# A change to a kernel

A Trainium2 kernel in raw Bass. Each change is traced through the code before it is run; then its result is given, and at the end why.

## The inputs

From the reference program:

~~~python
D_MODEL = 1024
BATCH = 1
SEQ = 256
DEPTH = 2
CTX_LEN = 256
GRID_W = 64
N_MOD = 9
D_FF = 2816
NORM_EPS = 1e-6
RWKV_HEAD = 64
D_RWKV = 3 * D_MODEL // 4
RWKV_HEADS = D_RWKV // RWKV_HEAD
DECAY_RANK = 64
ICLR_RANK = 64
GATE_RANK = 128
DECAY_SCALE = 0.606531
GN_EPS = 64e-5
D_FOURIER = D_MODEL // 4
FOURIER_GROUPS = 4
FOURIER_GROUP = D_FOURIER // FOURIER_GROUPS
D_A_IN = 3 * D_RWKV + DECAY_RANK + ICLR_RANK + GATE_RANK
D_EVEN_IN = D_A_IN + D_FOURIER
D_MIX_EVEN = D_RWKV + D_FOURIER
D_CONV = 3 * D_MODEL // 4
CONV_WIDTH = 31
POOL_WIDTHS = (2, 4, 8, 16)
D_POOL = D_MODEL // 4
POOL_GROUP = D_POOL // len(POOL_WIDTHS)
D_ODD_IN = 2 * D_CONV + D_POOL
D_MIX_ODD = D_CONV + D_POOL
HEAD_DIM = 64
ATTN_GROUPS = ((128, 1), (512, 4), (2048, 16))
N_GROUPS = len(ATTN_GROUPS)
HEADS_PER_GROUP = 6
N_ATTN_HEADS = N_GROUPS * HEADS_PER_GROUP
ATTN_WIDTH = N_ATTN_HEADS * HEAD_DIM
ATTN_OUT_WIDTH = HEADS_PER_GROUP * HEAD_DIM
NUM_BUCKETS = 32
MAX_DISTANCE = 2048
def setup_inputs(seed=0):
    out = dict(first_inputs(seed))
    for name, value in second_inputs(seed + 1).items():
        if name != "x":
            out[name + "_2"] = value
    return out
def setup_inputs(seed=0):
    import zlib
    import numpy as np
    out = dict(_drawn_inputs(seed))
    spreads = {}
    factors = {'ctx': 3.959,
     'c_ctx': 5.756,
     'e_k_k': 7.526,
     'e_gn_w': 7.342,
     'e_gn_b': 28.0,
     'o_conv_b': 8.0,
     'o_cnorm_g': 6.131,
     'o_pool_scale': 4.365,
     'rel_bias_2': 8.0,
     'b_in_2': 8.0}
    for name, (base, spread) in spreads.items():
        noise = np.random.default_rng([zlib.crc32(name.encode()), seed]).standard_normal(out[name].shape)
        drawn = base * np.exp(spread * noise) if base else spread * noise
        out[name] = __import__('jax').numpy.asarray(drawn.astype(out[name].dtype))
    for name, factor in factors.items():
        out[name] = (out[name] * factor).astype(out[name].dtype)
    return out
~~~

## The kernel

This version passes the check below. Parts that the changes do not touch are left out, as marked.

~~~python
from contextlib import ExitStack, contextmanager
import numpy as np
import concourse.bass as bass
from concourse import mybir
F32 = mybir.dt.float32
ALU = mybir.AluOpType
ACT = mybir.ActivationFunctionType
AX_X = mybir.AxisListType.X
P = 128
D = 1024
KD = D // P
SEQ = 256
DFF = 2816
KF = DFF // P
RW = 768
KR = RW // P
NMOD = 9
DS = 0.606531
GN_EPS = 64e-5
CONVW = 31
# ... lines 21 to 23 left out
E_IN_PAIRS = (10, 9, 0, 1, 2, 3, 4, 5, 6, 7, 8)
# ... lines 25 to 29 left out
RING = 4
SLOT = 2048
DOWN_SLOT = 11 * P
STREAM = []
ADA_TILES = 72
# ... lines 35 to 38 left out
ADA_ORDER = tuple(range(KD, 2 * KD)) + tuple(range(KD)) + tuple(range(2 * KD, 2 * ADA_TILES))
# ... lines 40 to 45 left out
SEVEN = ("f2_0", "f1_1", "f2_1", "fx_0", "fx_1")
# ... lines 47 to 68 left out
    table, slot, group = {}, 0, 0
# ... lines 70 to 72 left out
        st.first, st.group = slot, group
        table[name] = st
        slot, group = slot + slots, group + slots // per_group
    return table
ST = place_stages()
VEC = {}
# ... lines 79 to 90 left out
    def step(self, name):
        engine = name.split(".")[0]
        assert name not in self.found, name
        self.count[engine] = self.count.get(engine, 0) + 1
        self.found[name] = [self.count[engine], 0]
        if engine in self.open:
            self.open[engine].append(name)
        return self.sems[engine], 1
    def past(self, name, i=0):
        if self.known is None:
            return self.sems[name.split(".")[0]], 1
        at, per = self.known[name]
        return self.sems[name.split(".")[0]], (at + per * i if per else at)
# ... lines 104 to 118 left out
        self.pos = (st.first + j) % RING
        self.turn = (st.first + j) // RING + i
        g = j // st.per_group
        self.group = st.group + g + (RING // st.per_group) * i
        self.par = (st.group + g) % 2
# ... lines 124 to 126 left out
        self.item = g + (RING // st.per_group) * i
def program(nc, A, known):
    S = Steps(known)
    step, past = S.step, S.past
    with ExitStack() as ctx:
# ... lines 132 to 135 left out
        ring = sb("ring", RING, SLOT)
# ... lines 137 to 139 left out
        mod = sb("mod", 2, NMOD, KD, 2)
        gain = sb("gain", 2, 3, KD, 2)
# ... lines 142 to 145 left out
        rs = sb("rs", 2, SEQ)
        bias_step = sb("bias_step", 66)
        cond_k = sb("cond_k", KD, 2)
        sg = sb("sg", 2, 2 * SEQ)
        arena_floats = 36500
        arena = sb("arena", arena_floats)
        ps = ctx.enter_context(nc.psum_tensor("ps", [P, 8, 512], F32))
        cursor = [0]
        def take(*shape):
            n = int(np.prod(shape))
            ap = arena[:, cursor[0]:cursor[0] + n]
            cursor[0] += n
            assert cursor[0] <= arena_floats, (cursor[0], shape)
            letters = "abcde"[:len(shape)]
            if len(shape) > 1:
                ap = ap.rearrange(f"p ({' '.join(letters)}) -> p {' '.join(letters)}",
                                  **dict(zip(letters[1:], shape[1:])))
            return ap
        def V(name, k=0, n=1):
            at = VEC[name][0]
            if isinstance(k, int):
                return vec[:, at + k:at + k + n]
            return vec[:, bass.ds(k + at, n)]
# ... lines 169 to 174 left out
        landed = [sem(f"slot{k}_landed") for k in range(RING)]
        slots_used = sem("slots_used")
        psum_free = sem("psum_free")
# ... lines 178 to 186 left out
        brow_in = sem("brow_in")
        out_done = sem("out_done")
        def slots(eng, engine, name, peel=False):
# ... lines 190 to 208 left out
        def slots_flat(name):
            st = ST[name]
            for j in range(st.slots):
                s = Slot(st, 0, 0)
                s.i, s.l, s.n, s.key = 0, j, st.first + j, f"{name}_u{j}"
                s.pos, s.turn = (st.first + j) % RING, (st.first + j) // RING
                g = j // st.per_group
                s.group, s.par, s.item = st.group + g, (st.group + g) % 2, g
                s.opens, s.half = j % st.per_group == 0, j % st.per_group
                s.closes = s.half == st.per_group - 1
                yield s
        def hidden_tile(l):
            return l // 2 + 11 * (l % 2)
        def pairs_of(s, name):
            return (4, 0) if name.endswith("_gu") else (min(4, 11 - 4 * s.half), 4 * s.half)
# ... lines 224 to 230 stand in the diff
        def squares_of(name):
            return (y[:, 0:2], 1) if name == "n1" else (squares.unsqueeze(1), 2)
        JOINED = ("rp", "out")
        PROJECTIONS = {"qk_a": (0, 0), "v_a": (9, None), "qk_r": (14, 18), "v_r": (22, None), "g_r": (30, 34), "gate": (38, 50), "rp": (46, None), "out": (54, None)}
        def stage_of(name):
# ... lines 236 to 242 stand in the diff
        def projection_sums(s, name):
            return (late_sums if name[0] == "g" or stage_of(name)[0] in JOINED else early_sums)[:, s.n % 2]
        def projection_quads(s, name):
            return (late_quads if name[0] == "g" else early_quads)[:, s.n % 2]
# ... lines 247 to 252 left out
        def released(name):
            return ST[name].group + 2
# ... lines 255 to 272 left out
        cursor[0] = big_at
# ... lines 274 to 300 left out
        cursor[0] = 0
        u_pad = take(KR, SEQ + CONVW - 1)
# ... lines 303 to 305 left out
        sig_b = take(2, SEQ)
# ... lines 307 to 312 left out
        CONV_DVE = KR - CONV_PE
        cursor[0] = arena_floats - CONV_PE * CONVW * P
        taps = take(CONV_PE * CONVW, P)
        hid = arena[:, 0:KF * 512].rearrange("p (k s t) -> p k s t", k=KF, s=2)
        hid1 = arena[:, 0:KF * SEQ].rearrange("p (k s t) -> p k s t", k=KF, s=1)
        cursor[0] = KF * SEQ
        hid_sums = take(4, KF // 2, P)
        in_sums = take(4, 4, P)
# ... lines 321 to 326 stand in the diff
        wide_sums = take(2, 4, 512)
# ... lines 328 to 331 left out
        cursor[0] = 0
        qk_a = take(18, SEQ)
        v_a = take(2, 1280)
        qk_r = take(16, SEQ)
        v_r = take(2, 2048)
# ... lines 337 to 342 stand in the diff
        pt_sb = take(6, P)
# ... lines 344 to 346 left out
        cursor[0] = scratch_at
# ... lines 348 to 351 left out
        cursor[0] = 15360
        early_sums, early_quads, row_steps, ret_steps = take(2, 4, 512), take(2, 4, P), take(5, P), take(8, P)
        cursor[0] = 0
        late_sums, late_quads = take(2, 4, 512), take(2, 4, P)
        late_rot_a, late_rot_b = take(2, SEQ), take(2, SEQ)
        cursor[0] = 7168
        ret_sums = take(4, 8, P)
        mix_sums = take(4, 4, P)
        cursor[0] = 5120
# ... lines 361 to 400 left out
        def landed_by(name, s):
            return 16 * (s.turn + 1)
# ... lines 403 to 426 left out
        def _(pool):
# ... lines 428 to 476 left out
            def two_taps():
                i = 2 * taps_made[0]
                if i < CONV_PE * CONVW:
                    at = VEC["conv_w"][0] + CONV_DVE * CONVW + i
# ... lines 481 to 485 left out
            for name in ("f2_0", "f1_1"):
                for s, stage in seven_slots(name):
                    if s.l > 3:
                        pool.wait_ge(landed[s.pos], landed_by(stage, s))
                        two_taps()
            pool.wait_ge(psum_free, released("o_in"))
            pool.dma_start(pool_params, A["pool_params"]).then_inc(pool_in, 16)
            pool.wait_ge(psum_free, released("f2_1_gu"))
            pool.dma_start(rope, A["rope"]).then_inc(two_in, 16)
            pool.dma_start(decay, A["decay"]).then_inc(two_in, 16)
            pool.dma_start(sc_sb[0:32, 0, 0:512], A["onehot"]).then_inc(two_in, 16)
# ... lines 497 to 504 stand in the diff
                    nc.gpsimd.tensor_tensor(o_sq[:, 0:2], o_sq[:, 0:2], o_sq[:, 2:4], ALU.add) \
# ... lines 506 to 509 left out
                pool.wait_ge(psum_free, released(f"out{l}"))
# ... lines 511 to 519 stand in the diff
                    if s.opens:
# ... lines 521 to 527 stand in the diff
                                out, rhs_ = tile_of(s, m), x(k + kts * s.half)
                            else:
                                out, rhs_ = seg2(2 * s.par + m), x(k + kts * s.half)
                            last = mm(out, w, rhs_, start=(k == 0 and s.opens), stop=(k == kts - 1 and s.closes))
                    last.then_inc(slots_used, 1)
                    if behind and s.closes:
                        behind(s.item)
            def linear_tok(name, x):
                for s in slots(pe, "pe", name):
                    pe.wait_ge(landed[s.pos], landed_by(name, s))
                    pe.wait_ge(psum_free, s.group + 1)
# ... lines 539 to 549 left out
            def idle_products(n):
                for _ in range(n):
                    mm(ps[:, 7, 0:P], ones[:], blk[:], start=True, stop=True)
            def sums_behind(name, segs=1):
                sq, tiles = squares_of(name)
                groups = KD // tiles
                def group(g):
                    pe.wait_ge(*past(f"act.{name}_sq{g}"))
                    for k in range(tiles * g, tiles * g + tiles):
# ... lines 559 to 571 stand in the diff
                    for k in (2 * g, 2 * g + 1):
                        last = mm(ps[:, 4, 0:SEQ], ones[:], h[:, 0, k], start=(k == 0), stop=(k == KD - 1))
                    if g == 3:
                        last.then_inc(*step(f"pe.{name}_mean"))
                def behind(g):
# ... lines 577 to 581 left out
            def variance(name):
# ... lines 583 to 587 left out
                idle_products(12)
            REGION = {1: 0, 2: 1, 6: 2, 7: 3, 4: 4, 5: 5, 3: 6}
# ... lines 590 to 595 stand in the diff
                    sums = hid_sums if down else in_sums
                    early, late = slice(0, P), slice(P, SEQ)
                    weights = {1: quarter(s, 0), 2: quarter(s, 1), 4: quarter(s, 3), 5: w_sums[:, s.pos, 0],
# ... lines 599 to 602 left out
                    pe.wait_ge(landed[s.pos], landed_by(stage, s))
                    if s.opens:
                        pe.wait_ge(psum_free, s.group + 1)
                    if down and s.group == ST[stage].group:
                        pe.wait_ge(*past(f"dve.{name}_hid{base + pairs - 1}"))
# ... lines 608 to 619 stand in the diff
                                      skip_group_check=True)
                        if down and s.closes and number == 6:
                            last.then_inc(*step(f"pe.{s.key}_{number}"))
                    last.then_inc(slots_used, 1)
# ... lines 624 to 626 left out
            y1 = lambda k: y[:, 0, k, :]
# ... lines 628 to 984 left out
            for p in range(-1, UNITS + 2):
# ... lines 986 to 999 left out
                    halves_t(p)
# ... lines 1001 to 1012 stand in the diff
                for k in range(CONVW):
                    last = mm(ps[:, CONV_BANKS[n], 0:SEQ], taps[:, n * CONVW + k], u_pad[:, CONV_DVE + n, k:k + SEQ],
# ... lines 1015 to 1020 left out
            pe.wait_ge(psum_free, released("o_out"))
# ... lines 1022 to 1030 left out
                              start=(g % 2 == 0), stop=(g % 2 == 1))
# ... lines 1032 to 1044 stand in the diff
                    early, late = slice(0, P), slice(P, SEQ)
                    weights = {1: quarter(s, 0), 2: quarter(s, 1), 4: quarter(s, 3), 5: sums[:, 0], 6: sums[:, 1],
# ... lines 1047 to 1050 left out
                    for number in numbers:
                        if number == 1:
                            pe.wait_ge(landed[s.pos], landed_by(name, s))
# ... lines 1054 to 1063 stand in the diff
                                      start=(j == 0 and number in (1, 5)), stop=(j == 3), skip_group_check=True)
                    if numbers[-1] == 4:
                        last.then_inc(slots_used, 1)
# ... lines 1067 to 1123 left out
                def ret_out(hd):
                    pe.wait_ge(*past(f"dve.st{l}_{hd}"))
                    pe.wait_ge(*past(f"act.v_cen{l}_{hd}"))
                    if hd == 0:
                        pe.wait_ge(psum_free, released(f"g_r{l}"))
# ... lines 1129 to 1134 left out
                def ret_var(hd):
                    pe.wait_ge(*past(f"pool.osq_quarter{l}_{hd}"))
                    mm(ps[:, 7, SEQ:2 * SEQ], ones[:], o_sq[:, 0], start=True, stop=True) \
# ... lines 1138 to 1143 stand in the diff
                    s, name = with_attention[i // 2]
# ... lines 1145 to 1174 left out
                for s, name in joined_slots(l):
# ... lines 1176 to 1199 left out
                    last.then_inc(slots_used, 1)
# ... lines 1201 to 1206 left out
        def _(act):
            f = nc.scalar.activation
            def square(name, g, segs=1):
                sq, tiles = squares_of(name)
# ... lines 1211 to 1216 stand in the diff
                    .then_inc(*step(f"act.{name}_std"))
                for k in range(KD):
                    if name == "n0" and k == 0:
                        act.wait_ge(*past("pe.shifts"))
                        f(shift_rows[0:2], ps[0:2, 6:8, :].rearrange("p a b -> p (a b)"), ACT.Copy).then_inc(*step("act.shifts"))
                        act.wait_ge(*past("dve.n0_shift"))
                    act.wait_ge(*past(f"dve.{name}_y{k}"))
                    if final:
                        last = f(h[:, 0, k], y[:, 0, k], ACT.Copy)
                    else:
                        for sgm in range(segs):
                            last = f(y[:, sgm, k], y[:, sgm, k], ACT.Identity,
                                     bias=mod[:, l, 3 * idx, k, sgm:sgm + 1])
                    last.then_inc(*step(f"act.{name}_y{k}"))
            def seven(name, normed=None):
                for s, stage in seven_slots(name):
                    if stage.endswith("_gu"):
                        act.wait_ge(slots_used, s.n + 1)
                    elif s.closes:
# ... lines 1236 to 1244 stand in the diff
                            .then_inc(*step(f"act.{s.key}"))
# ... lines 1246 to 1248 left out
            f(cond, cond, ACT.Silu).then_inc(*step("act.cond"))
            act.wait_ge(vec_in, 16)
            f(cond_k[:].rearrange("p a b -> p (a b)"), V("cond", 0, 2 * KD), ACT.Silu).then_inc(*step("act.cond_k"))
            act.wait_ge(x_in, 16)
            act.wait_ge(psum_free, released("f1_0_gu"))
# ... lines 1254 to 1380 left out
            for p in range(-1, UNITS + 2):
                for lev in range(1, LEVELS + 1):
# ... lines 1383 to 1391 left out
                    if lev == 5:
                        rhs_copy(p - 1, 3)
# ... lines 1394 to 1407 stand in the diff
                act.wait_ge(*past(f"dve.conv{k}_{CONVW - 1}"))
# ... lines 1409 to 1411 left out
            for n in range(CONV_PE):
# ... lines 1413 to 1416 left out
                f(u_sq[:, k], ps[:, CONV_BANKS[n], 0:SEQ], ACT.Square, bias=V("conv_b", k)).then_inc(*step(f"act.cn_sq{k}"))
# ... lines 1418 to 1420 left out
            f(rs[:, 0], ps[:, 4, 0:SEQ], ACT.Sqrt, bias=V("eps6"), scale=1.0 / RW).then_inc(*step("act.cn_std"))
            act.wait_ge(*past("pe.pool"))
            f(p_ch[0:64].rearrange("p a b -> p (a b)"), ps[0:64, 5:7, :].rearrange("p a b -> p (a b)"), ACT.Copy) \
# ... lines 1424 to 1431 stand in the diff
            act.wait_ge(*past("dve.dist_bias"))
            act.dma_start(A["scratch"], dist_bias[0:18].unsqueeze(1).to_broadcast([18, P, 512])).then_inc(bias_out, 16)
            for l in range(2):
# ... lines 1435 to 1441 left out
                def weights_copy(n):
                    act.wait_ge(*past(f"pe.pt{l}_{n}"))
                    nb = 3 * (QT[n][1] + 1)
                    f(pt_sb.rearrange("p a b -> p (a b)")[:, 0:nb * P],
                      ps[:, 5:7, :].rearrange("p a b -> p (a b)")[:, SEQ:SEQ + nb * P], ACT.Copy).then_inc(*step(f"act.pt{l}_{n}"))
                def values_copy(n):
# ... lines 1448 to 1450 left out
                    f(y_a[rows, hd // 2, qt * P:(qt + 1) * P], ps[rows, 7, n % 2 * P:(n % 2 + 1) * P], ACT.Copy) \
                        .then_inc(*step(f"act.ya{l}_{n}"))
                def first_product(s, name):
# ... lines 1454 to 1460 stand in the diff
                    act.dma_start(strip, strips).then_inc(strips_in, 16)
                qk_r_slots = list(slots_flat(f"qk_r{l}"))
# ... lines 1463 to 1473 left out
                def center_values(hd):
                    cols = slice(512 * hd, 512 * hd + 512)
                    act.wait_ge(psum_free, ST[f"v_r{l}"].group + 2 * hd + 4)
                    for mt in range(2):
                        at = 2 * hd + mt
# ... lines 1479 to 1481 left out
                    pair = slice(2 * hd, 2 * hd + 2)
# ... lines 1483 to 1532 left out
        def _(v):
            tt, ts, stt = nc.vector.tensor_tensor, nc.vector.tensor_scalar, nc.vector.scalar_tensor_tensor
            links = [0]
            def link(ins):
                links[0] += 1
# ... lines 1538 to 1546 stand in the diff
                for k in range(KD):
                    for sgm in range(segs):
                        last = stt(y[:, sgm, k], h[:, sgm, k], gains(k, sgm), rs[:, sgm], ALU.mult, ALU.mult)
                    last.then_inc(*step(f"dve.{name}_y{k}"))
                    if k == 2 and behind_first:
                        behind_first()
            def projection_sum(s, name, part):
                both, less, own, rest = (projection_sums(s, name)[:, i] for i in range(4))
                if part == 0:
                    v.wait_ge(landed[s.pos], landed_by(name, s))
                    tt(both, quarter(s, 2), quarter(s, 3), ALU.add).then_inc(*step(f"dve.both_{s.key}"))
# ... lines 1558 to 1564 left out
            def projection_slots(l):
                return [(s, f"{n}{l}") for n in PROJECTIONS if n not in JOINED for s in slots_flat(f"{n}{l}")]
            def whole_sum(s, name):
                for part in range(3):
                    projection_sum(s, name, part)
            def weight_sums(s, stage):
                n = pairs_of(s, stage)[0]
                v.wait_ge(landed[s.pos], landed_by(stage, s))
                both, less, own, rest = (w_sums[:, s.pos, i, 0:n * P] for i in range(4))
                tt(both, quarter(s, 2, n), quarter(s, 3, n), ALU.add).then_inc(*step(f"dve.both_{s.key}"))
                tt(own, quarter(s, 0, n), quarter(s, 2, n), ALU.subtract)
                v.wait_ge(*past(f"dve.both_{s.key}"))
                tt(less, both, quarter(s, 0, n), ALU.subtract).then_inc(*step(f"dve.less_{s.key}"))
            def last_sum(s, stage):
                n = pairs_of(s, stage)[0]
                less, rest = (w_sums[:, s.pos, i, 0:n * P] for i in (1, 3))
                v.wait_ge(*past(f"dve.less_{s.key}"))
                tt(rest, quarter(s, 1, n), less, ALU.subtract).then_inc(weights_summed, 1)
            def first_weight_sums(name, which=slice(0, 2)):
                for s, stage in seven_slots(name)[which]:
                    weight_sums(s, stage)
                    last_sum(s, stage)
# ... lines 1587 to 1596 left out
            def joined_tiles(s, used, closing, between=(), quad=None):
# ... lines 1598 to 1610 left out
                tt(quad[:, 3], quad[:, 6], banks[:, 6], ALU.add).then_inc(*step(f"dve.{s.key}_gate"))
# ... lines 1612 to 1624 stand in the diff
                    j = s.l // 2
                    near, far = hid1[:, j, 0], hid1[:, j + 11, 0]
                    if n == 0:
                        v.wait_ge(*past(f"dve.{s.key}_hid"))
# ... lines 1629 to 1637 left out
                for n, (s, stage) in enumerate(todo):
                    ahead = todo[n + 2] if n + 2 < len(todo) else None
                    if s in gu:
                        before = gu[s.l - 1] if s.l else None
                        ends_pair = before is not None and before.l % 2 == 1
                        def first(before=before, ends_pair=ends_pair, ahead=ahead):
# ... lines 1644 to 1646 left out
                            last_sum(*ahead)
# ... lines 1648 to 1653 stand in the diff
                            for part in range(3):
                                pair_sums(s, part)
                        continue
                    if ahead is not None:
# ... lines 1658 to 1675 stand in the diff
                        v.wait_ge(slots_used, s.n + 1)
                    for m in range(tiles):
                        k = tiles * s.item + m
                        for sgm in range(segs):
                            at = (3 * l + which) * 2 * KD
                            hv = h[:, sgm, bass.ds(k, 1), :].rearrange("p a b -> p (a b)")
                            assert segs == 1
# ... lines 1683 to 1690 stand in the diff
                        k = 2 * item + m
                        last = stt(h[:, 0, k], tiles[:, m], gate[:, l, which, k, 0:1], h[:, 0, k], ALU.mult, ALU.add)
                    last.then_inc(psum_free, 1)
                return finish
            def scaled_sum(item, tiles):
                hv = h[:, 0, 2 * item:2 * item + 2, :]
                stt(hv, hv, ALPHA, tiles, ALU.mult, ALU.add).then_inc(psum_free, 1)
# ... lines 1698 to 2043 left out
            for p in range(-1, UNITS + 2):
# ... lines 2045 to 2074 left out
                    joined(p)
# ... lines 2076 to 2089 stand in the diff
            def conv_tap(k, i):
                if i == 0:
                    v.wait_ge(psum_free, ST["o_in"].group + k + 3)
                    ts(u_acc[:, k], u_pad[:, k, 0:SEQ], V("conv_w", CONVW * k), V("conv_b", k), ALU.mult, ALU.add) \
                        .then_inc(*step(f"dve.conv{k}_0"))
                else:
                    v.wait_ge(*past(f"dve.conv{k}_{i - 1}"))
                    stt(u_acc[:, k], u_pad[:, k, i:i + SEQ], V("conv_w", CONVW * k + i), u_acc[:, k], ALU.mult, ALU.add) \
                        .then_inc(*step(f"dve.conv{k}_{i}"))
# ... lines 2099 to 2104 stand in the diff
                    for k, i in taps_of_pairs[begun:begun + 14]:
# ... lines 2106 to 2109 left out
            for s in slots(v, "dve", "o_q"):
                v.wait_ge(slots_used, s.n + 1)
                nc.vector.tensor_copy(q_tok, tiles_of(s)).then_inc(psum_free, 1)
            v.wait_ge(*past("act.cn_std"))
            nc.vector.reciprocal(rs[:, 0], rs[:, 0]).then_inc(*step("dve.cn_rstd"))
# ... lines 2115 to 2121 left out
            for m in range(2):
                last = ts(y[:, 0, 6 + m], ps[:, 7, m * SEQ:(m + 1) * SEQ], V("pool_scale", m), None, ALU.mult)
# ... lines 2124 to 2131 stand in the diff
            def projection_out(s, name, ahead):
                base, l = stage_of(name)
                bank, quad = quarters_bank(s), projection_quads(s, name)
                if base in ("v_a", "v_r"):
                    at = 256 * s.l
                    values, row, steps = (v_a, at, row_steps) if base == "v_a" else (v_r, 1280 + at, ret_steps)
                    lo, hi, second = values[:, 0, at:at + P], values[:, 1, at:at + P], values[:, :, at + P:at + 2 * P]
                    v.wait_ge(slots_used, s.n + 1)
                    tt(quad[:, 3], bank[:, 0], brow[:, row:row + P], ALU.add).then_inc(*step(f"dve.{s.key}_one"))
                    v.wait_ge(*past(f"dve.{s.key}_one"))
                else:
                    tiles = DESTINATION[base]
# ... lines 2144 to 2181 left out
            for l in range(2):
                todo = projection_slots(l)
# ... lines 2184 to 2189 stand in the diff
                        tt(row_steps, rows[:, :, 1], rows[:, :, 0], ALU.subtract)
# ... lines 2191 to 2194 left out
                def score(n):
# ... lines 2196 to 2198 left out
                    src = ps[:, 4:6, :].rearrange("p a (g t) -> p (a g) t", t=SEQ)[:, 0:3, 0:width]
                    bias = strip.rearrange("p (g x) t -> p g x t", g=3)[:, :, hd, SEQ - width:]
# ... lines 2201 to 2368 left out
    pair = np.stack([np.stack([s < t, s <= t]), np.stack([s > t, s >= t])]).astype(float)
# ... lines 2370 to 2404 left out
    tiles = lambda a: np.ascontiguousarray(np.asarray(a, f).reshape(-1, P).T)
# ... lines 2406 to 2409 left out
        at = np.cumsum([0, 1152, 1152, 1152, 1024, 1024, 2048, 2048, 1024, 1024])
# ... lines 2411 to 2414 left out
    cols = np.asarray(x["ada_w"], f).transpose(0, 2, 1).reshape(2 * ADA_TILES, P, D)[list(ADA_ORDER)]
# ... lines 2416 to 2458 left out
        at, n = VEC[name]
# ... lines 2460 to 2464 left out
    put("final_g", tiles(x["final_g"]))
# ... lines 2466 to 2481 left out
        cols = slice(t * P, (t + 1) * P)
# ... lines 2483 to 2503 left out
    for _ in range(2):
# ... lines 2505 to 2509 left out
~~~

## The check

Each version is built for the chip and then run in the instruction-level simulator with its race detector on. The run must end, and the outputs must be finite and agree with the reference within bounds. A version can fail by a data race, a semaphore race, a deadlock, NaN or inf, wrong values, a read of memory that it has not written, or a refusal by the build. The simulator fills memory that was never written with NaN and refuses most reads of bytes that still belong to an earlier tile.

## Change 1, to the kernel above

~~~diff
--- before.py
+++ after.py
@@ -224,7 +224,18 @@
         def quarter(s, i, n=4):
             return ring[:, s.pos, 512 * i:512 * i + n * P]
         def summed_at(s, name):
-            return 34 * SEVEN.index(name.rsplit("_", 1)[0]) + (22 if name.endswith("_down") else 0) + s.l + 1
+            stage = name.rsplit("_", 1)[0]
+            raw_before = sum(n in RAW_NORM for n in SEVEN[:SEVEN.index(stage) + 1])
+            return 34 * SEVEN.index(stage) - raw_before + (22 if name.endswith("_down") else 0) + s.l + 1
+        RAW_NORM = {"f2_0": "n2", "f1_1": "n3", "f2_1": "n5"}
+        RAW_BY_DVE = {"n2": (2, 3), "n3": (3,), "n4": (3,), "n5": (3,), "n6": (3,)}
+        RAW_AT = {"n2": (0, 2), "n3": (1, 0), "n4": (1, 1), "n5": (1, 2)}
+        def raw_of(name):
+            return raw_final if name == "n6" else raw_tiles
+        def raw_gain(name, k):
+            return V("final_g", k) if name == "n6" else gain[:, RAW_AT[name][0], RAW_AT[name][1], k, 0:1]
+        def raw_ready(name, g):
+            return f"dve.{name}_raw{g}" if g in RAW_BY_DVE[name] else f"act.{name}_raw{g}"
         BEFORE = {"n1": "f1_0_down", "n2": "e_out", "n3": "f2_0_down", "n4": "f1_1_down", "n5": "o_out", "n6": "f2_1_down"}
         def updated(name, g):
             return ST[name].group + g + 3
@@ -236,7 +247,7 @@
             return name[:-1], int(name[-1])
         def projected_at(s, name):
             base, l = stage_of(name)
-            return 58 * l + PROJECTIONS[base][0] + s.l + 1
+            return 58 * l - 1 + PROJECTIONS[base][0] + s.l + 1
         def bias_at(s, name):
             base, l = stage_of(name)
             return 66 * l + PROJECTIONS[base][1] + 2 * s.l
@@ -321,6 +332,8 @@
         squares = in_sums.rearrange("p a b t -> p (a b t)").rearrange("p (k t) -> p k t", k=KD)
         w_sums = take(RING, 4, 512)
         quads = take(2, 8, P)
+        raw_tiles = take(KD, SEQ + 1)
+        raw_shift = take(2)
         ada_shifts = arena[:, 0:ADA_SHIFT * 2 * D].rearrange("p (n c d) -> p n c d", n=ADA_SHIFT, c=2)
         cursor[0] = KF * 512
         wide_in_sums = take(4, 4, SEQ)
@@ -337,6 +350,7 @@
         g_r = take(16, SEQ)
         gates = take(16, SEQ)
         brow = take(1280 + 2048)
+        raw_final = arena[:, cursor[0]:cursor[0] + KD * SEQ].rearrange("p (k t) -> p k t", k=KD)
         strip = take(18, SEQ)
         scratch_at = cursor[0]
         sc_sb = take(2, 3 * SEQ)
@@ -497,8 +511,7 @@
             pool.dma_start(sc_sb[0:32, 0, 512:530], A["rel_bias"]).then_inc(two_in, 16)
             pool.dma_start(sc_sb[0:18, 1, 0:512], A["distmask"]).then_inc(two_in, 16)
             for l in range(2):
-                if l:
-                    pool.wait_ge(psum_free, released("g_r0"))
+                pool.wait_ge(psum_free, released("g_r0") if l else ST["f2_1_gu"].group + 4)
                 pool.dma_start(brow, A["brow"][l:l + 1, :].to_broadcast([P, 3328])).then_inc(brow_in, 16)
                 for hd in range(RET_H):
                     pool.wait_ge(*past(f"act.osq{l}_{hd}"))
@@ -511,9 +524,13 @@
         @block.tensor
         def _(pe):
             mm = nc.tensor.matmul
-            def linear(name, x, n, kts=KD, tiles=2, ready=None, behind=None, half_ready=None):
+            def linear(name, x, n, kts=KD, tiles=2, ready=None, behind=None, half_ready=None, raw_first=None):
                 st = ST[name]
                 for s in (slots_flat(name) if ready or behind else slots(pe, "pe", name)):
+                    if raw_first and s.l == 0:
+                        raw_slot(s, name, raw_first, lambda m: ps[:, 5 + m],
+                                 lambda m, k: ring[:, s.pos, (k * tiles + m) * P:(k * tiles + m + 1) * P], {6: (3,)})
+                        continue
                     pe.wait_ge(landed[s.pos], landed_by(name, s))
                     if half_ready and s.l < 2:
                         pe.wait_ge(*past(half_ready(s.l)))
@@ -521,7 +538,7 @@
                         pe.wait_ge(psum_free, s.group + 1)
                     for m in range(tiles):
                         for k in range(kts):
-                            if ready and s.l == 0 and m == 0:
+                            if ready and s.l == (1 if raw_first else 0) and m == 0:
                                 pe.wait_ge(*past(ready(k)))
                             w = ring[:, s.pos, (k * tiles + m) * P:(k * tiles + m + 1) * P]
                             if n == SEQ:
@@ -559,13 +576,34 @@
                         last = mm(seg2(norm_bank(name))[:, 0:segs], ones[:], sq[:, :, k], start=(k == 0), stop=(k == KD - 1))
                     if g == groups - 1:
                         last.then_inc(*step(f"pe.{name}_sum"))
-                        idle_products(12)
+                        if name not in RAW_BY_DVE:
+                            idle_products(12)
                 def behind(g):
                     if g:
                         group(g - 1)
-                    if g == groups - 1:
+                    if g == groups - 1 and name not in RAW_BY_DVE:
                         group(g)
+                behind.group = group
                 return behind
+            def raw_slot(s, stage, name, out, weights, last_sums):
+                raw = raw_of(name)
+                cols = raw.shape[2]
+                pe.wait_ge(landed[s.pos], landed_by(stage, s))
+                pe.wait_ge(psum_free, s.group + 1)
+                for m in range(2):
+                    for k in range(KD):
+                        if m == 0 and k in last_sums:
+                            for g in last_sums[k]:
+                                sums_of[name].group(g)
+                        if m == 0 and k % 2 == 0:
+                            pe.wait_ge(*past(raw_ready(name, k // 2)))
+                            if k == 0 and name != "n6":
+                                pe.wait_ge(*past(f"act.{name}_raw_shift"))
+                        last = mm(out(m)[:, 0:cols], weights(m, k), raw[:, k, 0:cols], start=(k == 0), stop=(k == KD - 1))
+                last.then_inc(slots_used, 1)
+            sums_of = {}
+            for norm_name in RAW_BY_DVE:
+                sums_of[norm_name] = sums_behind(norm_name)
             def means_behind(name, stage):
                 def group(g):
                     pe.wait_ge(psum_free, updated(stage, g))
@@ -590,6 +628,11 @@
             def seven(name, src, normed, behind):
                 for s, stage in seven_slots(name):
                     down = stage.endswith("_down")
+                    if name in RAW_NORM and not down and s.l == 0:
+                        raw_slot(s, stage, normed, lambda m: ps[:, 2 * s.par + m], lambda m, k: quarter(s, 2 * m + k // 4)[:, k % 4 * P:(k % 4 + 1) * P],
+                                 {4: (0, 1, 2), 6: (3,)} if normed == "n2" else {6: (3,)})
+                        continue
+                    first_of = s.l == (1 if name in RAW_NORM else 0)
                     pairs, base = pairs_of(s, stage)
                     tile = (lambda k: hid1[:, k, 0]) if down else src
                     far = KF // 2 if down else 4
@@ -608,12 +651,12 @@
                     for number in (1, 2, 5, 7, 6, 3, 4):
                         if number == 5:
                             pe.wait_ge(weights_summed, summed_at(s, stage))
-                        if not down and s.l == 0 and number > 3:
+                        if not down and first_of and number > 3:
                             pe.wait_ge(*past(f"dve.{name}_in{number}"))
                         at = REGION[number]
                         out = ps[:, 2 * s.par + at // 4, at % 4 * P:(at % 4 + 1) * P]
                         for j in range(pairs):
-                            if not down and s.l == 0 and number < 3:
+                            if not down and first_of and number < 3:
                                 pe.wait_ge(*past(f"act.{normed}_y{j + 4 * (number - 1)}"))
                             last = mm(out, weights[number][:, j * P:(j + 1) * P], inputs[number](base + j),
                                       start=(s.opens and j == 0 and number in (1, 5)), stop=(s.closes and j == pairs - 1),
@@ -1001,12 +1044,9 @@
                 between(p, 2 * LEVELS)
                 beside(p, 2 * LEVELS)
             even_products(KD)
-            norm_sums_of = sums_behind("n2")
-            for g in range(4):
-                norm_sums_of(g)
-            seven("f2_0", y1, "n2", sums_behind("n3"))
-            seven("f1_1", y1, "n3", sums_behind("n4"))
-            linear("o_in", y1, SEQ, ready=lambda k: f"act.n4_y{k}")
+            seven("f2_0", y1, "n2", sums_of["n3"])
+            seven("f1_1", y1, "n3", sums_of["n4"])
+            linear("o_in", y1, SEQ, ready=lambda k: f"act.n4_y{k}", raw_first="n4")
             pe.wait_ge(psum_free, released("o_q"))
             pe.wait_ge(*past(f"pool.tap{CONV_PE * CONVW // 2 - 1}"))
             for n in range(CONV_PE):
@@ -1032,13 +1072,14 @@
             last.then_inc(*step("pe.pool_w"))
             pe.wait_ge(*past("act.cn_y"))
             pe.wait_ge(*past("dve.pool_y"))
-            linear("o_out", y1, SEQ, behind=sums_behind("n5"))
-            seven("f2_1", y1, "n5", sums_behind("n6"))
+            linear("o_out", y1, SEQ, behind=sums_of["n5"])
+            seven("f2_1", y1, "n5", sums_of["n6"])
             pe.wait_ge(two_in, 80)
             mm(ps[0:18, 5, :], sc_sb[0:32, 0, 512:530], sc_sb[0:32, 0, 0:512], start=True, stop=True) \
                 .then_inc(*step("pe.dist"))
             for l in range(2):
                 normed = "n6" if l == 0 else "ln01"
+                first_h = 1 if l == 0 else 0
                 def projected(s, name, numbers):
                     base, _ = stage_of(name)
                     sums = projection_sums(s, name)
@@ -1054,10 +1095,10 @@
                             pe.wait_ge(psum_free, s.group + 1)
                         if number == 5:
                             pe.wait_ge(projection_summed, projected_at(s, name))
-                        if base == "qk_a" and s.l == 0 and number > 3:
+                        if base == "qk_a" and s.l == first_h and number > 3:
                             pe.wait_ge(*past(f"dve.h{l}_in{number}"))
                         for j in range(4):
-                            if base == "qk_a" and s.l == 0 and number < 3:
+                            if base == "qk_a" and s.l == first_h and number < 3:
                                 pe.wait_ge(*past(f"act.{normed}_y{j + 4 * (number - 1)}"))
                             w, x = weights[number][:, j * P:(j + 1) * P], inputs[number](j)
                             last = mm(quarters_bank(s)[:, REGION[number]], *((x, w) if base in ("v_a", "v_r") else (w, x)),
@@ -1138,6 +1179,10 @@
                         .then_inc(*step(f"pe.ovar{l}_{hd}"))
                 for name in (f"qk_a{l}", f"v_a{l}"):
                     for s in slots_flat(name):
+                        if l == 0 and name == "qk_a0" and s.l == 0:
+                            raw_slot(s, name, "n6", lambda m: ps[:, 2 * s.par + m],
+                                     lambda m, k: quarter(s, 2 * m + k // 4)[:, k % 4 * P:(k % 4 + 1) * P], {6: (3,)})
+                            continue
                         projected(s, name, HALF[0] + HALF[1])
                 with_attention = [(s, f"{n}{l}") for n in ("qk_r", "v_r") for s in slots_flat(f"{n}{l}")]
                 for i in range(HALVES):
@@ -1211,6 +1256,14 @@
                 act.wait_ge(psum_free, updated(BEFORE[name], g))
                 f(sq[:, :, tiles * g:tiles * g + tiles], h[:, 0:segs, tiles * g:tiles * g + tiles, :], ACT.Square) \
                     .then_inc(*step(f"act.{name}_sq{g}"))
+            def raw(name, g):
+                act.wait_ge(psum_free, updated(BEFORE[name], g))
+                for k in (2 * g, 2 * g + 1):
+                    last = f(raw_of(name)[:, k, 0:SEQ], h[:, 0, k], ACT.Copy, scale=raw_gain(name, k))
+                last.then_inc(*step(f"act.{name}_raw{g}"))
+            def shift_column(name):
+                l, c = RAW_AT[name]
+                f(raw_tiles[:, :, SEQ:SEQ + 1], mod[:, l, 3 * c, :, 0:1], ACT.Copy).then_inc(*step(f"act.{name}_raw_shift"))
             def norm(name, segs, l, idx, final=False):
                 act.wait_ge(*past(f"pe.{name}_sum"))
                 f(rs[:, 0:segs], seg2(norm_bank(name))[:, 0:segs], ACT.Sqrt, bias=V("eps6"), scale=1.0 / D) \
@@ -1236,9 +1289,18 @@
                         act.wait_ge(*past(f"pe.{s.key}_6"))
                     else:
                         continue
+                    if name in RAW_NORM and stage.endswith("_gu") and s.l == 0:
+                        act.wait_ge(*past(f"dve.{s.key}_gate"))
+                        f(sg[:, s.par, 0:SEQ], quads[:, s.par, 2:4].rearrange("p a t -> p (a t)"), ACT.Silu,
+                          bias=raw_shift[:, 0:1]).then_inc(*step(f"act.{s.key}"))
+                        continue
                     f(quads[:, s.par, 7], ps[:, 2 * s.par, 0:P], ACT.Copy).then_inc(*step(f"act.{s.key}_one"))
                     if normed and stage.endswith("_down"):
+                        if s.item == 0 and normed != "n6":
+                            shift_column(normed)
                         square(normed, s.item)
+                        if s.item not in RAW_BY_DVE[normed]:
+                            raw(normed, s.item)
                     if stage.endswith("_gu"):
                         act.wait_ge(*past(f"dve.{s.key}_gate"))
                         f(sg[:, s.par, 0:SEQ], quads[:, s.par, 2:4].rearrange("p a t -> p (a t)"), ACT.Silu) \
@@ -1394,14 +1456,22 @@
                         if unit(p):
                             own_blocks(p)
                     fill(p, 2 * lev)
+            shift_column("n2")
             for g in range(4):
                 square("n2", g)
+                if g not in RAW_BY_DVE["n2"]:
+                    raw("n2", g)
             norm("n2", 1, 0, 2)
             seven("f2_0", "n3")
             norm("n3", 1, 1, 0)
             seven("f1_1", "n4")
             norm("n4", 1, 1, 1)
             for s in slots_flat("o_in"):
+                if s.l == 0:
+                    act.wait_ge(*past(f"dve.{s.key}_gate"))
+                    f(sig_b[:, s.par], quads[:, 1, 0:2].rearrange("p a t -> p (a t)"), ACT.Sigmoid, bias=raw_shift[:, 1:2]) \
+                        .then_inc(*step(f"act.{s.key}"))
+                    continue
                 act.wait_ge(slots_used, s.n + 1)
                 f(sig_b[:, s.par], tile_of(s, 1), ACT.Sigmoid).then_inc(*step(f"act.{s.key}"))
             def squared(k):
@@ -1424,8 +1494,11 @@
                 .then_inc(*step("act.pool"))
             act.wait_ge(*past("dve.cn_y"))
             f(y[:, 0, 0:KR, :], u_acc, ACT.Silu).then_inc(*step("act.cn_y"))
+            shift_column("n5")
             for g in range(4):
                 square("n5", g)
+                if g not in RAW_BY_DVE["n5"]:
+                    raw("n5", g)
             norm("n5", 1, 1, 2)
             seven("f2_1", "n6")
             norm("n6", 1, 0, 0, final=True)
@@ -1454,7 +1527,7 @@
                     act.wait_ge(slots_used, s.n + 1)
                     f(projection_quads(s, name)[:, 3], quarters_bank(s)[:, 0], ACT.Identity, bias=V("b_in", bias_at(s, name))) \
                         .then_inc(*step(f"act.{s.key}_one"))
-                for s in slots_flat(f"qk_a{l}"):
+                for s in list(slots_flat(f"qk_a{l}"))[1 - l:]:
                     first_product(s, f"qk_a{l}")
                 if l == 0:
                     act.wait_ge(bias_out, 16)
@@ -1538,9 +1611,20 @@
                 name = f"dve.link{links[0]}"
                 ins.then_inc(*step(name))
                 return name
-            def norm(name, segs, gains, behind_first=None, meanwhile=None):
-                if meanwhile:
-                    whole_sum(*meanwhile)
+            def raw(name, g):
+                v.wait_ge(psum_free, updated(BEFORE[name], g))
+                for k in (2 * g, 2 * g + 1):
+                    last = ts(raw_of(name)[:, k, 0:SEQ], h[:, 0, k], raw_gain(name, k), None, ALU.mult)
+                last.then_inc(*step(f"dve.{name}_raw{g}"))
+            def last_raw(name):
+                for g in RAW_BY_DVE[name]:
+                    raw(name, g)
+            def raw_out(s, gate_tile, up_tile, gate_ps, up_ps, columns):
+                v.wait_ge(slots_used, s.n + 1)
+                tt(gate_tile, gate_ps[:, 0:SEQ], rs[:, 0], ALU.mult)
+                nc.vector.tensor_copy(raw_shift.unsqueeze(2), columns).then_inc(*step(f"dve.{s.key}_gate"))
+                return tt(up_tile, up_ps[:, 0:SEQ], rs[:, 0], ALU.mult)
+            def norm(name, segs, gains, behind_first=None):
                 v.wait_ge(*past(f"act.{name}_std"))
                 nc.vector.reciprocal(rs[:, 0:segs], rs[:, 0:segs]).then_inc(*step(f"dve.{name}_rstd"))
                 v.wait_ge(*past(f"dve.{name}_rstd"))
@@ -1612,13 +1696,19 @@
                 v.wait_ge(*past(f"dve.{s.key}_two"))
                 tt(quad[:, 0:2], quad[:, 5:6].to_broadcast([P, 2, P]), banks[:, 4:6], ALU.add).then_inc(*closing())
                 extra[2]()
-            def seven(name, src, normed, finish, following=None):
+            def seven(name, src, normed, finish, following=None, raw_next=None):
                 input_sums((name, normed), src)
                 todo = seven_slots(name)
                 gu = [s for s, stage in todo if stage.endswith("_gu")]
+                def flat_quad(s, at):
+                    return quads[:, s.par, at:at + 2].rearrange("p a t -> p (a t)")
                 def hidden(s):
                     v.wait_ge(*past(f"act.{s.key}"))
                     v.wait_ge(psum_free, s.group + 3)
+                    if name in RAW_NORM and s.l == 0:
+                        stt(hid1[:, hidden_tile(0), 0], flat_quad(s, 0), raw_shift[:, 1:2], sg[:, s.par, 0:SEQ], ALU.add,
+                            ALU.mult).then_inc(*step(f"dve.{s.key}_hid"))
+                        return
                     tt(hid1[:, hidden_tile(s.l), 0], sg[:, s.par, 0:SEQ], quads[:, s.par, 0:2].rearrange("p a t -> p (a t)"),
                        ALU.mult).then_inc(*step(f"dve.{s.key}_hid"))
                 def pair_sums(s, n):
@@ -1648,6 +1738,12 @@
                             if ends_pair:
                                 pair_sums(before, 0)
                         rest = [(lambda part=part, before=before: pair_sums(before, part)) for part in (1, 2)] if ends_pair else []
+                        if name in RAW_NORM and s.l == 0:
+                            raw_out(s, flat_quad(s, 2), flat_quad(s, 0), ps[:, 2 * s.par], ps[:, 2 * s.par + 1],
+                                    ps[:, 2 * s.par:2 * s.par + 2, SEQ:SEQ + 1]).then_inc(psum_free, 1)
+                            weight_sums(*ahead)
+                            last_sum(*ahead)
+                            continue
                         joined_tiles(s, (slots_used, s.n + 1), lambda: (psum_free, 1), [first] + rest)
                         if s is gu[-1]:
                             hidden(s)
@@ -1658,18 +1754,20 @@
                         weight_sums(*ahead)
                         last_sum(*ahead)
                     elif following and not s.closes:
-                        first_weight_sums(following)
+                        first_weight_sums(following, slice(1, 2))
                     if s.closes:
                         joined_tiles(s, (slots_used, s.n + 1), lambda: step(f"dve.{s.key}_second"))
                         v.wait_ge(*past(f"dve.{s.key}_second"))
                         v.wait_ge(*past(f"dve.{s.key}_gate"))
                         finish(s.item, quads[:, s.par, 0:4].rearrange("p (m a) t -> p m (a t)", m=2))
+                        if raw_next and s.item == 3:
+                            last_raw(raw_next)
             def add_gated(name, segs, l, which, tiles, after_third):
                 for s in slots(v, "dve", name):
                     if not s.closes:
                         continue
                     if s.item == 3 and name != "e_out":
-                        first_weight_sums(after_third)
+                        first_weight_sums(after_third, slice(1, 2))
                     if name == "e_out" and s.item < 3:
                         v.wait_ge(*past(f"pe.even{s.item}"))
                     else:
@@ -1683,8 +1781,8 @@
                             last = stt(hv, even_tile(k) if name == "e_out" else tile_of(s, m),
                                        gate_f[:, bass.ds(at + 2 * k + sgm, 1)], hv, ALU.mult, ALU.add)
                     last.then_inc(psum_free, 1)
-                    if s.item == 3 and name == "e_out":
-                        first_weight_sums(after_third, slice(1, 2))
+                    if s.item == 3:
+                        last_raw(RAW_NORM[after_third])
             def gated(l, which):
                 def finish(item, tiles):
                     for m in (0, 1):
@@ -2076,14 +2174,14 @@
                 chunk_out(before, 3)
                 fill(p, 12)
                 if p == UNITS:
-                    first_weight_sums("f2_0", slice(0, 1))
+                    first_weight_sums("f2_0", slice(1, 2))
             v.wait_ge(*past(f"dve.mixed{KR - 1}"))
             v.wait_ge(ups_in, 16 * (KR + 1))
             add_gated("e_out", 1, 0, 1, 2, "f2_0")
             norm("n2", 1, gains(0, 2))
-            seven("f2_0", y[:, 0], "n2", gated(0, 2), "f1_1")
+            seven("f2_0", y[:, 0], "n2", gated(0, 2), "f1_1", "n3")
             norm("n3", 1, gains(1, 0))
-            seven("f1_1", y[:, 0], "n3", gated(1, 0))
+            seven("f1_1", y[:, 0], "n3", gated(1, 0), raw_next="n4")
             nc.vector.memset(u_pad[:, :, 0:15], 0.0)
             nc.vector.memset(u_pad[:, :, 15 + SEQ:], 0.0)
             norm("n4", 1, gains(1, 1))
@@ -2099,6 +2197,14 @@
             taps_of_pairs = [(k + x, i) for k in (0, 2) for i in range(CONVW) for x in (0, 1)]
             begun = 0
             for s in slots_flat("o_in"):
+                if s.l == 0:
+                    up = quads[:, 0, 0:2].rearrange("p a t -> p (a t)")
+                    raw_out(s, quads[:, 1, 0:2].rearrange("p a t -> p (a t)"), up, ps[:, 6], ps[:, 5],
+                            ps[:, 5:7, SEQ:SEQ + 1]).then_inc(*step("dve.o_in_up"))
+                    v.wait_ge(*past("dve.o_in_up"))
+                    v.wait_ge(*past(f"act.{s.key}"))
+                    stt(u_pad[:, 0, 15:15 + SEQ], up, raw_shift[:, 0:1], sig_b[:, s.par], ALU.add, ALU.mult).then_inc(psum_free, 1)
+                    continue
                 v.wait_ge(*past(f"act.{s.key}"))
                 tt(u_pad[:, s.l, 15:15 + SEQ], tile_of(s, 0), sig_b[:, s.par], ALU.mult).then_inc(psum_free, 1)
                 if 1 <= s.l < 5:
@@ -2124,8 +2230,8 @@
             last.then_inc(*step("dve.pool_y"))
             add_gated("o_out", 1, 1, 1, 2, "f2_1")
             norm("n5", 1, gains(1, 2))
-            seven("f2_1", y[:, 0], "n5", gated(1, 2))
-            norm("n6", 1, lambda k, sgm: V("final_g", k), meanwhile=projection_slots(0)[0])
+            seven("f2_1", y[:, 0], "n5", gated(1, 2), raw_next="n6")
+            norm("n6", 1, lambda k, sgm: V("final_g", k))
             v.wait_ge(*past("pe.dist"))
             tt(dist_bias[0:18], ps[0:18, 5, :], sc_sb[0:18, 1, 0:512], ALU.add).then_inc(*step("dve.dist_bias"))
             DESTINATION = {"qk_a": qk_a, "qk_r": qk_r, "g_r": g_r, "gate": gates}
@@ -2184,6 +2290,18 @@
                 h_input_sums(l, "n6" if l == 0 else "ln01")
                 whole_sum(*todo[1])
                 for n in range(14):
+                    if l == 0 and n == 0:
+                        s, name = todo[0]
+                        pair = projection_quads(s, name)[:, 0:4].rearrange("p (m a) t -> p m (a t)", m=2)
+                        v.wait_ge(slots_used, s.n + 1)
+                        tt(pair, ps[:, 2 * s.par:2 * s.par + 2, 0:SEQ], rs[:, 0].unsqueeze(1).to_broadcast([P, 2, SEQ]), ALU.mult) \
+                            .then_inc(*step("dve.qk_first"))
+                        v.wait_ge(*past("dve.qk_first"))
+                        for m in range(2):
+                            last = ts(qk_a[:, m], pair[:, m], V("b_in", m), None, ALU.add)
+                        last.then_inc(psum_free, 1)
+                        whole_sum(*todo[2])
+                        continue
                     if n == 9:
                         v.wait_ge(brow_in, 16 * (l + 1))
                         rows = brow[:, 0:1280].rearrange("p (n m t) -> p n m t", n=5, m=2)
~~~

### Trace

1. The hunks, in order.
 - `summed_at`: subtracts one per stage of `RAW_NORM`. New `RAW_*` tables. `projected_at`: minus 1.
 - Arena: `raw_tiles` (8 x 257), `raw_shift` (2), `raw_final` laid over `strip`.
 - Pool: the first `brow` DMA now waits on `psum_free`.
 - PE: `raw_first` in `linear` (banks 5, 6). `sums_behind` defers its last group. `raw_slot` is new. `seven`, `o_in` and `qk_a0` skip their usual slot 0.
 - ACT: `raw`, `shift_column`, slot-0 Silu and Sigmoid with a bias. `first_product` starts from slot 1 for l=0.
 - DVE: `raw`, `raw_out`, slot-0 branches. `first_weight_sums` takes `slice(1, 2)`. `meanwhile` is gone.

2. Arena offsets in floats. `hid1` 0–5632, `hid_sums` to 11264, `in_sums` to 13312, `w_sums` to 21504, `quads` to 23552, `raw_tiles` to 25608, `raw_shift` to 25610. In the attention map `qk_a` ends at 4608, `v_a` at 7168, `qk_r` at 11264, `v_r` at 15360, `g_r` at 19456, `gates` at 23552, `brow` at 26880. `raw_final` is 26880–28928, inside `strip` (to 31488). `sc_sb` starts at 31488. `taps` starts at 28564 (31·2·128 floats, as the pairs reach k=3, so `CONV_DVE` is 4), but its last reader is the convolution, before `n6`. No limit is exceeded.

3. Does the `brow` DMA overwrite `raw_tiles`, `raw_shift`? They do overlap. PE opens group g at `psum_free` ≥ g+1, so releasing g makes it g+3, as `hidden` uses. `ST["f2_1_gu"].group + 4` is thus the release of slot 1. By then DVE has passed `raw_out` of slot 0, hence PE has read `raw_tiles`. `hidden(slot 0)` reads `raw_shift`; `ends_pair`, `first` and `[first] + rest` place work on `before` inside slot 1's `joined_tiles`, whose last operation carries `closing()`. The body at 1644–1646 is left out, but `hidden` is not called otherwise for a non-last slot. ACT's bias read is before `act.{s.key}`, which `hidden` awaits. The new wait closes it.

4. Is `raw_final` overwritten by `strip` before PE reads it? `act.dma_start(strip, strips)` follows the loop `list(slots_flat(...))[1 - l:]`, where each trip waits `slots_used >= s.n + 1` for slot 1 upward. Slot 0's last matmul has incremented before that.

5. Counts. `f2_0` slot 1: 0 − 1 + 0 + 1 + 1 = 1, the first increment. Its slot 2 gives 2, from `last_sum(*ahead)` in the raw branch. A stage has 34 − 1 = 33. `f1_1` slot 1: 34 − 2 + 2 = 34 = 33 + 1, made at n=32 by `elif following`. `f2_1` slot 1: 68 − 3 + 2 = 67 = 66 + 1. `fx_0` slot 0: 102 − 3 + 1 = 100, after 99. `qk_a0` slot 1: −1 + 0 + 1 + 1 = 1; `whole_sum(*todo[1])` supplies it, and `todo[2]` is made at n=0. For l=1 the base is 57. All agree.

6. Arithmetic of a gu slot. The terms are `both`=q2+q3, `less`=both−q0, `rest`=q1−less, so row 0 is (q0, q1) and row 1 (q2, q3). `quarter(s, 2 * m + k // 4)` takes row m. In `joined_tiles`, `quad[:, 3]` gets product 3, so `quads` 2:4 is row 0, the gate, and 0:2 is row 1, the up part. `raw_out` puts bank `2*s.par` in 2:4 and `2*s.par+1` in 0:2. The shift columns land as gate, up; Silu takes `raw_shift[:, 0:1]`, `stt` takes `1:2`. `RAW_AT` matches `norm("n2", 1, 0, 2)` and its siblings.

7. `o_in` slot 0: up is m=0 in bank 5, gate m=1 in bank 6; columns come as up, gate; Sigmoid uses `1:2` and the product `0:1`, matching `tile_of(s, 1)` for the sigmoid. `qk_a0` slot 0: `V("b_in", m)` agrees with `bias_at` = 0 for row 0. That row 0 goes to `qk_a[:, 0]` depends on lines 2144–2181, left out.

8. PSUM. Each output is at most 257 fp32, within 512, and has its bank to itself, with `start` at k=0. By the Trainium skill's PSUM page, `first_mm` clears the bits of the whole bank, so the interleaved sums of squares must sit in another bank; `norm_bank` is left out. The `pe.dist` matmul on bank 5 now falls before `n6`'s last group; this matters only if that sum is in bank 5, which is not shown. DVE operands: each `tt` of `raw_out` has one PSUM tensor and SBUF `rs`, which that page permits.

9. Does slot 0 of `f2_0` now write PSUM too early? It used to wait for `act.n2_y0`, which follows every `e_out` release. Now it waits `psum_free >= s.group + 1`, items 0–2 released. Item 3 may still be read. The m=0 bank is written from k=0, while k=4 waits for `dve.n2_raw2`, issued after item 3's add; so m=1's bank is safe. Only item 3 lying in bank `2*par` would collide. `even_tile` is left out. If item i held bank i, item 3 would be bank 3, an m=1 bank.

10. Does `first_weight_sums("f2_0", slice(1, 2))` at `p == UNITS` hang? It waits for slot 1 to land, which needs its ring position's previous slot used. The passing code did this with slot 0 there, so the first `e_out` slot is used before `even_products(KD)`. The waits `pe.even{s.item}` for items 0–2 fit products accumulated by k, so slots would be freed progressively and the second soon after. Lines 2045–2074 are left out, as is the even-phase buffer map that decides whether `w_sums[:, pos 2]` is free. This stays open.

11. Order of the norm. PE in `raw_slot` waits raw data, then at k=6 `act.*_sq3`, then emits `pe.{name}_sum`; ACT makes `std`, DVE the reciprocal, then `raw_out`. `last_raw` precedes `norm` on DVE and waits only for its own earlier `psum_free` increment. No cycle. The `squares` bytes are rewritten by the input sums only after `pe.{name}_sum`.

12. `raw_tiles` reuse: ACT writes `n3` data during `f2_0_down`, after the `f2_0` gu reads. The shift column is awaited at k=0. `raw_shift` is rewritten by DVE only after `past(act.{s.key})` of the previous use. `rs[:, 0]` is rewritten by ACT only after a later `pe.*_sum`, `pe.*_var` or the convolution's sum. `h` is copied into `raw_final` before `norm(..., final=True)` overwrites it: DVE's `y` steps follow its raw copy, and ACT's own copies precede.

13. Legality: ACT Copy with a per-partition scale fits `func(scale * in + bias)`, and the Trainium skill's ScalarE page allows `[128,1]` pointer operands. `stt` and `ts` use forms already in the kernel. The `[P, 8, 1]` and `[P, 2, 1]` shapes match.

14. Weighing: counts, operand order and overlaps close. What remains open is the destination of row 0, the sum's bank, the early slot-1 weight sum (hang, or overwritten even-phase data) and item 3's bank, none shown to fail. The riskiest new access is the `brow` DMA over `raw_tiles`, closed by `ST["f2_1_gu"].group + 4`. A pass is forecast.

Verdict before the run: it passes the check (chance of passing: 69 in 100).

### Result

The version passed the check. It also gave the right result on a Trainium2 chip.

## Why change 1 passed

A near version failed with a data race:

~~~text
RaceCondition: Single-core race (core 0)
WRITE(arena) without proper synchronization with prior op READ(arena) which is Activation instruction #594, but this WRITE is only synchronized with Activation instructions through #593. The current op is SDMA packets on SWDGE queue 0 (qPoolDynamic) engines 0,1,2,3,4,5,6,7,8,9,10,11,12,13,14,15 (#89 on engine 0).
Prior Instruction I-19047 : ACT Activation wait:S[dve_step]>=1526 out=[dt.float32@sg_set:[[1024, 128], [1, 256]]] in=[dt.float32@arena_set+21760:[[36500, 128], [1, 256]], dt.float32@arena_set+25608:[[36500, 128], [1, 1]], 1, 0] func=ActivationFunctionType.Silu  update:S[act_step]++1
[cut]
~~~

From that version to this one:

~~~diff
--- before.py
+++ after.py
@@ -512,5 +512,5 @@
             pool.dma_start(sc_sb[0:18, 1, 0:512], A["distmask"]).then_inc(two_in, 16)
             for l in range(2):
-                pool.wait_ge(psum_free, released("g_r0") if l else ST["f2_1_gu"].group + 3)
+                pool.wait_ge(psum_free, released("g_r0") if l else ST["f2_1_gu"].group + 4)
                 pool.dma_start(brow, A["brow"][l:l + 1, :].to_broadcast([P, 3328])).then_inc(brow_in, 16)
                 for hd in range(RET_H):
~~~

The riskiest place is the first `brow` load. `raw_tiles` and `raw_shift` lie after `quads` in the arena, at 23552 to 25610, and `brow` covers 23552 to 26880 in the attention map. So the Pool DMA overwrites the shift column that ACT and DVE still read for slot 0 of `f2_1_gu`.

The line that keeps it right is `ST["f2_1_gu"].group + 4`. In the near version it was `+ 3`, which is met when slot 0's pair is released. That release is the `.then_inc(psum_free, 1)` on `raw_out`'s last multiply. The Silu with `bias=raw_shift[:, 0:1]` waits for `slots_used` and, of DVE, only for `dve.{s.key}_gate`, and DVE makes that release without waiting for `act.{s.key}`, so nothing orders the Silu before it.

The message shows this: ACT #594 reads `arena_set+25608`, the float offset of `raw_shift`, and Pool's DMA is synchronized with ACT only through #593. #594 also reads 21760, inside `quads`, which `brow` does not cover.

With `+ 4` the DMA waits for slot 1's release. DVE's `hidden` of slot 0 waits `past(f"act.{s.key}")` and reads `raw_shift[:, 1:2]`; it is handed on through slot 1's extras (the body is left out). The rule, that a write needs a wait covering every earlier reader on another engine, comes from the message and the code.

The trace in hindsight. The forecast was right. Step 3 decided it: it found the overlap, took `+ 4` as slot 1's release and named both readers of `raw_shift`. Its numbers recount: `brow` 23552 to 26880, `raw_shift` at 25608, the latter also in the near version's message. One wording of step 3 is inexact: in `joined_tiles` the printed call `extra[2]()` follows the operation that carries `closing()`; for slot 1 `rest` is empty, so only `first` is passed, and the conclusion stands. Step 3 inferred from left-out lines where `hidden` of slot 0 runs; steps 7, 8, 9 and 10 left open the destination of row 0, the sum's bank, the bank of item 3 and the early slot-1 sum. The passing run settles these for the simulator, and the right result on the chip agrees for that run.

To carry over. When new scratch shares arena bytes with a later DMA destination, list every reader of that scratch and check that the DMA's wait counts an increment made after the last of them; a PSUM release made by one engine need not cover a read on another.
